# A change to a kernel

A Trainium2 kernel in raw Bass. Each change is traced through the code before it is run; then its result is given, and at the end why.

## The inputs

From the reference program:

~~~python
D_MODEL = 1024
BATCH = 1
SEQ = 512
DEPTH = 1
MIX_W = 1024
CONV_K = 3
CONV_GROUPS = 8
N_HEADS = 16
HEAD_DIM = 64
N_KV = 4
HPG = N_HEADS // N_KV
KV_W = N_KV * HEAD_DIM
L_CMP = 32
STRIDE_CMP = 16
CMP_HIDDEN = 128
L_SEL = 64
N_SEL_BLOCKS = 16
WINDOW = 512
Q_BLOCK = 16
CHUNK = 128
GM_GROUPS = 8
GM_GW = MIX_W // GM_GROUPS
N_BRANCH = 3
EPS = 1e-6
NEG = -1e30
A_OFF = 0
A_COLS = 4 * MIX_W
B_OFF = A_OFF + A_COLS
B_COLS = 2 * MIX_W + 6 * KV_W + 3 * N_HEADS
C_OFF = B_OFF + B_COLS
C_COLS = 3 * MIX_W
G_OFF = C_OFF + C_COLS
G_COLS = N_BRANCH * D_MODEL
IN_COLS = G_OFF + G_COLS
_first_inputs = first_inputs
_narrow_inputs = first_inputs
N_META = 16
BLOCK_Q = 128
SB_HEADS = 4
SP_HEADS = 4
IDX_HEADS = 8
IDX_DIM = 32
TOPK_MAX = 256
DF_HEADS = 4
N_BUCKETS = 32
MAX_DISTANCE = 128
N_BIAS_HEADS = SP_HEADS + DF_HEADS
D_FF = 2816
CONV_WIDTH = 3
NEG_INF = -1e30
SB_W = SB_HEADS * HEAD_DIM
SP_W = SP_HEADS * HEAD_DIM
DF_W = DF_HEADS * 2 * HEAD_DIM
D_IN = sum(SPLITS)
def setup_inputs(seed=0):
    out = dict(first_inputs(seed))
    for name, value in second_inputs(seed + 1).items():
        if name != "x":
            out[name + "_2"] = value
    for name, value in third_inputs(seed + 2).items():
        if name != "x":
            out[name + "_3"] = value
    return out
def setup_inputs(seed=0):
    import zlib
    import numpy as np
    out = dict(_drawn_inputs(seed))
    spreads = {}
    factors = {'lam_k1_2': 4.607,
     'norm_mix_g_3': 2.684,
     'fox_q_norm_g_3': 2.842,
     'fox_k_norm_g_3': 10.315,
     'conv_norm_g_3': 4.849,
     'conv_norm_b_3': 12.338,
     'norm_ffn_g_3': 3.605,
     'ffn_dw_b_3': 2.993}
    for name, (base, spread) in spreads.items():
        noise = np.random.default_rng([zlib.crc32(name.encode()), seed]).standard_normal(out[name].shape)
        drawn = base * np.exp(spread * noise) if base else spread * noise
        out[name] = __import__('jax').numpy.asarray(drawn.astype(out[name].dtype))
    for name, factor in factors.items():
        out[name] = (out[name] * factor).astype(out[name].dtype)
    return out
~~~

## The kernel

This version passes the check below. Parts that the changes do not touch are left out, as marked.

~~~python
import math
from contextlib import ExitStack, contextmanager
import numpy as np
import concourse.bass as bass
from concourse import mybir
F32 = mybir.dt.float32
F32R = mybir.dt.float32r
ALU = mybir.AluOpType
ACT = mybir.ActivationFunctionType
AX_X = mybir.AxisListType.X
P = 128
D = 1024
KT = D // P
S = 512
# ... lines 15 to 68 left out
    def tile(self, t, T, rows=P):
        return self.hi[0:rows, t, 0:T], self.lo[0:rows, t, 0:T]
class WeightStream:
# ... lines 72 to 85 left out
        at = first + c
# ... lines 87 to 92 left out
    def round(self, act, first, c, r=0, per=0):
        at = first + c
# ... lines 95 to 99 left out
        act.activation(self.hi[:, at % CUT, :], self.raw[:, at % RAW, :], ACT.Copy).then_inc(self.hi_done, 1)
    def rest(self, pool, first, c, r=0, per=0):
        at = first + c
# ... lines 103 to 129 left out
        cols = slice(half * w, (half + 1) * w)
# ... lines 131 to 135 left out
class Phase:
    def __init__(self, steps, tiles, act_step=None, dve_step=None, act_links=0, dve_links=0, parts=None):
        self.steps, self.tiles, self.act_step, self.dve_step, self.parts = steps, tiles, act_step, dve_step, parts
        self.act_links, self.dve_links, self.cuts = act_links, dve_links, 0 if parts is None else 1
        self.per_step = sum((ks + KT - 1) // KT for _, ks, _ in tiles)
# ... lines 141 to 143 left out
def project_phases(nc, ws, phases, n, w, unroll, scratch=()):
    for number, ph in enumerate(phases):
        ph.first = ws.take(ph.per_step * ph.steps)
        ph.per = ph.per_step * unroll
        ph.base = sum(e.steps for e in phases[:number])
        ph.act_base = sum(e.steps * e.act_links for e in phases[:number])
        ph.dve_base = sum(e.steps * (e.dve_links + e.cuts) for e in phases[:number])
        assert ph.per % CUT == 0 or ph.steps <= 2 * unroll
        assert number == 0 or phases[number - 1].steps % unroll == 0
        assert ph.parts is None or number == len(phases) - 1
    with stage(nc, "act_done", "step_done", "act_link", "dve_link", "rest_done") as (sems, sbuf, psum, begin):
# ... lines 155 to 169 left out
        def _(pool):
            for ph in phases:
                def ahead(r, count, _):
                    at = Round(ph.first, r, ph.per)
                    for u in range(count):
                        for c in range(u * ph.per_step, (u + 1) * ph.per_step):
                            ws.rest(pool, *at.args(c + AHEAD))
                        if ph.parts is not None:
# ... lines 178 to 183 left out
        def _(pe):
            for ph in phases:
                def multiply(r, count, start):
                    at = Round(ph.first, r, ph.per)
                    for u in range(count):
# ... lines 189 to 191 left out
                        for j, (source, ks, rows) in enumerate(ph.tiles):
# ... lines 193 to 203 left out
        def _(act):
            for ph in phases:
                def finish(r, count, start):
                    at = Round(ph.first, r, ph.per)
                    for u in range(count):
# ... lines 209 to 211 left out
                        if ph.act_step is not None:
                            act.wait_ge(ws.used, ph.first + (i + 1) * ph.per_step)
                            chain = Chain(act, act_link, ph.act_base + i * ph.act_links)
                            last = ph.act_step(act, chain, i, lambda j: out_of(u, j), {k: v[:, u] for k, v in tmp.items()})
                            last.then_inc(step_done if ph.dve_step is None else act_done, 1)
                            assert chain.n == ph.act_links
                rounds(act, ph.steps, unroll, finish)
        if any(ph.dve_step is not None for ph in phases):
            @block.vector
            def _(dve):
                for ph in phases:
                    def finish(r, count, start):
                        for u in range(count):
                            i = r * unroll + u
                            if ph.act_step is not None:
# ... lines 227 to 229 left out
                            if ph.parts is not None and not start:
                                dve.wait_ge(rest_done, (r - 1) * unroll + u + 1)
                            chain = Chain(dve, dve_link, ph.dve_base + i * (ph.dve_links + ph.cuts))
                            last = ph.dve_step(dve, chain, i, lambda j: out_of(u, j), {k: v[:, u] for k, v in tmp.items()})
                            if ph.parts is not None:
# ... lines 235 to 288 left out
def rms_norm(nc, k, A, source, T, n, w, gain, shift=None, halves=None, dest=None):
    with stage(nc, "squared", "summed", "mean_done", "root_done", "scale_done", "spread", "loaded", "scaled", "full_done", "hi_done", "lo_done", "added") as (sems, sbuf, psum, begin):
# ... lines 291 to 305 left out
        def _(act):
# ... lines 307 to 312 left out
            if halves is not None:
                for t in range(KT):
                    act.wait_ge(scaled, t + 1)
                    if shift is not None:
                        act.activation(full[:, t % 4, :], full[:, t % 4, :], ACT.Identity, bias=shift(t)).then_inc(full_done, 1)
                        act.wait_ge(full_done, t + 1)
                    act.activation(halves.hi[:, t, 0:T], full[:, t % 4, :], ACT.Copy).then_inc(hi_done, 1)
        @block.gpsimd
        def _(pool):
            if halves is not None:
# ... lines 323 to 345 left out
        def _(dve):
# ... lines 347 to 353 left out
            dve.reciprocal(scale[:, 0], scale[:, 1]).then_inc(scale_done, 1)
# ... lines 355 to 358 left out
            for t in range(KT):
                if halves is not None and t >= 4:
# ... lines 361 to 366 left out
                if dest is not None:
# ... lines 368 to 373 left out
            if dest is None:
# ... lines 375 to 401 left out
def paced(*spans):
    marks = []
    for lane, (weights, begin, end) in enumerate(spans):
        at, total = 0.0, sum(weights)
# ... lines 406 to 413 left out
        for _ in program:
# ... lines 415 to 433 left out
    def __init__(self, at, opens, closes, ks, products, act=None, dve=None, store=None, act_after=0, dve_after=0):
        self.at, self.opens, self.closes, self.ks, self.products = at, opens, closes, ks, products
        self.act, self.dve, self.store, self.act_after, self.dve_after = act, dve, store, act_after, dve_after
class Dense(Lane):
    def __init__(self, sem, psum, ws, units, chunks):
# ... lines 439 to 443 left out
        self.slots = sum(unit.ks for unit in units) + 1
        self.weights = [1] * self.slots
        assert sum(len(unit.opens) for unit in units) == chunks == sum(unit.closes for unit in units)
# ... lines 447 to 452 left out
        for u, unit in enumerate(units):
            before = self.takes[u - 2] if u >= 2 else 0
            self.takes.append(before + (unit.act is not None) + (unit.dve is not None))
# ... lines 456 to 459 left out
    def turn(self, k, unit):
# ... lines 461 to 472 left out
    def sp(self, sp):
        def finish(u):
            if self.units[u].store is not None:
# ... lines 476 to 478 left out
        for u, unit in enumerate(self.units):
            for k in range(unit.ks):
                if self.turn(k, unit):
# ... lines 482 to 490 left out
    def pool(self, pool):
        for u, unit in enumerate(self.units):
            for k in range(unit.ks):
                if self.turn(k, unit):
# ... lines 495 to 500 left out
    def pe(self, pe):
        for u, unit in enumerate(self.units):
# ... lines 503 to 516 left out
    def act(self, act):
        def finish(u):
            if self.units[u].act is not None:
# ... lines 520 to 522 left out
        for u, unit in enumerate(self.units):
            for k in range(unit.ks):
                if self.turn(k, unit):
# ... lines 526 to 534 left out
    def dve(self, dve):
        def finish(u):
            if self.units[u].dve is not None:
# ... lines 538 to 540 left out
        for u, unit in enumerate(self.units):
# ... lines 542 to 551 left out
def feature_units(ws, at, source, n, w, act=None, dve=None, store=None, ready=None, act_after=0, dve_after=0):
    def unit(half):
        cols = slice(half * w, (half + 1) * w)
        def products(pe, slot, k, acc):
            block = slice(k * P, (k + 1) * P)
            x_hi, x_lo = source(k)
            if ready is not None and half == 0:
# ... lines 559 to 561 left out
        def taker(take):
            return None if take is None else lambda eng, acc: take(eng, half, acc[:, 0:w])
# ... lines 564 to 569 left out
        rows = min(P, tok - t * P)
        cols = slice(t * P, t * P + rows)
# ... lines 572 to 582 left out
class HeadNorm(Lane):
    def __init__(self, sem, sbuf, psum, k, A, heads, dim, n, w, rows=P, gains=None):
        self.k, self.A, self.heads, self.dim, self.n, self.w, self.rows, self.gains = k, A, heads, dim, n, w, rows, gains
# ... lines 586 to 596 left out
        self.weights = [1] * self.slots
# ... lines 598 to 600 left out
        rows = self.A["rows_of_halves" if self.per == 2 else "rows_of_tiles"]
        sp.dma_start(self.to_rows[:, :], rows[0:self.groups, 0:len(self.heads) * P]).then_inc(self.loaded, 16)
        yield
    def act(self, act):
        for i, (tile, _) in enumerate(self.heads):
# ... lines 606 to 635 left out
    def dve(self, dve):
        for _ in self.heads:
# ... lines 638 to 643 left out
        dve.reciprocal(self.scale[:, 0], self.scale[:, 1]).then_inc(self.inverted, 1)
        yield
        if self.gains is not None:
            dve.wait_ge(*self.gains)
        yield
        for i, (tile, gain) in enumerate(self.heads):
            dve.wait_ge(self.spread, i + 1)
            dve.scalar_tensor_tensor(self.flat(tile), self.flat(tile), gain, self.wide[0:self.rows, :, 0:self.w], ALU.mult, ALU.mult
                                     ).then_inc(self.done, 1)
            yield
class Part:
    def __init__(self, q, keys, table, values, gate=None, extra=None, penalty=None):
        self.q, self.keys, self.table, self.values = q, keys, table, values
        self.gate, self.extra, self.penalty = gate, extra, penalty
        self.nq, self.nk = q.shape[1], keys.shape[1]
        self.blocks = [(c, min(P, self.nk - c)) for c in range(0, self.nk, P)]
class PairAttend(Lane):
    ITEMS, TURN, WEIGH = 4, 3, 4
    def __init__(self, sem, sbuf, psum, k, groups, wide, longest, tables=None, score_sets=1):
        self.k, self.groups, self.tables, self.sets, self.longest = k, groups, tables, score_sets, longest
        self.items, self.of = [], []
        for g, (members, out) in enumerate(groups):
            for m, item in enumerate(members):
                self.items.append(item)
# ... lines 668 to 674 stand in the diff
        self.scores_ready, self.max_ready, self.exp_done = sem("scores_ready"), sem("max_ready"), sem("exp_done")
        self.row_inverted, self.weights_ready, self.turned = sem("row_inverted"), sem("weights_ready"), sem("turned")
        self.turned_read, self.weighted, self.out_read = sem("turned_read"), sem("weighted"), sem("out_read")
        self.biased, self.first_weighed, self.built = sem("biased"), sem("first_weighed"), sem("built")
        self.probs = sbuf("probs", [P, 2 * self.ITEMS, longest])
        self.bias_sum = sbuf("bias_sum", [P, longest]) if self.penalties_to[N] else None
        self.probs_t = sbuf("probs_t", [P, 4, 512])
        self.low = sbuf("low", [P, 2 * self.ITEMS, 1])
        self.row_sum = sbuf("row_sum", [P, 2 * self.ITEMS, 1])
        self.row_inv = sbuf("row_inv", [P, 2 * self.ITEMS, 1])
        self.scores = psum("scores", [P, 2 * score_sets, 1024 if wide else 512])
        self.turn = psum("turn", [P, 512])
# ... lines 687 to 692 stand in the diff
        return self.scores[0:self.items[i][m].nq, 2 * (i % self.sets) + m, c:e]
    def pool(self, pool):
        if self.tables is not None:
            build, firsts = self.tables
            for s in range(self.slots):
                if s == 0:
                    build(pool, 0).then_inc(self.built, 1)
                if s >= 1 and s - 1 in firsts and firsts.index(s - 1) + 1 < len(firsts):
                    n = firsts.index(s - 1) + 1
                    if n >= 2:
                        pool.wait_ge(self.max_ready, 2 * firsts[n - 1])
                    build(pool, n).then_inc(self.built, 1)
                yield
    def pe(self, pe):
        N = len(self.items)
        def scores(i):
            a, b, _ = self.items[i]
            if i >= self.sets:
                pe.wait_ge(self.max_ready, 2 * (i - self.sets + 1))
            pieces = [(c, min(a.nk, c + 512)) for c in range(0, a.nk, 512)]
            for c, e in pieces:
                for m, part in ((0, a), (1, b)):
                    last = pe.matmul(self.score_at(i, m, c, e), part.q, part.keys[:, c:e], start=True, stop=part.extra is None)
                    if e == a.nk and part.extra is None:
                        last.then_inc(self.scores_ready, 1)
            if a.extra is not None:
                for c, e in pieces:
                    for m, part in ((0, a), (1, b)):
                        last = pe.matmul(self.score_at(i, m, c, e), part.extra[0][:, 0:part.nq], part.extra[1][:, c:e], start=False, stop=True)
                        if e == a.nk:
                            last.then_inc(self.scores_ready, 1)
        def turn(i, m):
            part, n = self.items[i][m], self.turns_to[i] + m
# ... lines 726 to 734 stand in the diff
            g, opens, closes = self.of[i]
            pe.wait_ge(self.turned_read, self.turns_to[i + 1])
            if opens and g >= 1:
                pe.wait_ge(self.out_read, g)
            for n, (c, kb) in enumerate(a.blocks):
                for m, part in ((0, a), (1, b))[:1 if joined else 2]:
                    rows = slice(0, P) if joined else slice(m * HD, (m + 1) * HD)
                    last = pe.matmul(self.out_acc[rows, 0:part.nq], part.values[n], self.probs_t[0:kb, 2 * (i % 2) + m, n * part.nq:(n + 1) * part.nq],
                                     start=opens and n == 0, stop=closes and n == len(a.blocks) - 1)
            last.then_inc(self.weighted, 1)
        for s in range(self.slots):
            turns = s - self.TURN if 0 <= s - self.TURN < N else None
            if s < N:
                scores(s)
            if turns is not None:
# ... lines 750 to 765 stand in the diff
                at, table = self.place(i, m), part.table
                if part.penalty is not None:
                    if n_biased >= 1:
                        dve.wait_ge(self.max_ready, 2 * i + m)
                    n_biased += 1
                    dve.tensor_tensor(self.bias_sum[0:part.nq, 0:part.nk], part.table, part.penalty, ALU.add).then_inc(self.biased, 1)
                    dve.wait_ge(self.biased, n_biased)
                    table = self.bias_sum[0:part.nq, 0:part.nk]
                if self.tables is not None and m == 0 and i in self.tables[1]:
                    dve.wait_ge(self.built, self.tables[1].index(i) + 1)
                dve.wait_ge(self.scores_ready, 2 * i + m + 1)
                if m == 0 and i >= self.ITEMS:
                    dve.wait_ge(self.turned, self.turns_to[i - self.ITEMS + 1])
                dve.tensor_tensor_reduce(self.probs[0:part.nq, at, 0:part.nk], self.score_at(i, m, 0, part.nk), table,
                                         1.0, 3e38, ALU.add, ALU.min, self.low[0:part.nq, at, :]).then_inc(self.max_ready, 1)
        def share(i):
# ... lines 782 to 788 stand in the diff
                dve.wait_ge(self.first_weighed, done // 2 + 1)
                dve.scalar_tensor_tensor(rows[0], rows[0], inv[0], rows[1], ALU.mult, ALU.add).then_inc(self.weights_ready, 1)
            else:
                for m, part in ((0, a), (1, b)):
                    gated = () if part.gate is None else (ALU.mult,)
                    dve.tensor_scalar(rows[m], rows[m], inv[m], part.gate, ALU.mult, *gated).then_inc(self.weights_ready, 1)
        for s in range(self.slots):
            if s < N:
                lowest(s)
            if 1 <= s < N + 1:
                invert(s - 1)
                share(s - 1)
            yield
    def act(self, act):
        N = len(self.items)
        def exponential(i, m):
            part, at = self.items[i][m], self.place(i, m)
            rows = self.probs[0:part.nq, at, 0:part.nk]
            act.wait_ge(self.max_ready, 2 * i + m + 1)
            act.activation(rows, rows, ACT.Exp, bias=self.low[0:part.nq, at, :], scale=-1.0,
                           accum_out=self.row_sum[0:part.nq, at, :]).then_inc(self.exp_done, 1)
        def read_turned(i, m):
            part, n = self.items[i][m], self.turns_to[i] + m
            act.wait_ge(self.turned, n + 1)
# ... lines 813 to 818 stand in the diff
            last = act.activation(to[0:rows, 0:len(full) * part.nq], self.turn[0:rows, 0:len(full) * part.nq], ACT.Copy)
            for b, (c, kb) in enumerate(rest, len(full)):
                cols = slice(b * part.nq, (b + 1) * part.nq)
                last = act.activation(to[0:kb, cols], self.turn[0:kb, cols], ACT.Copy)
            last.then_inc(self.turned_read, 1)
        for s in range(self.slots):
            turns = s - self.TURN if 0 <= s - self.TURN < N else None
            done = s - self.WEIGH - 1
            if done >= 0 and self.of[done][2]:
                g = self.of[done][0]
                out = self.groups[g][1]
                act.wait_ge(self.weighted, done + 1)
                act.activation(out, self.out_acc[:, 0:out.shape[1]], ACT.Copy).then_inc(self.out_read, 1)
            if turns is not None:
# ... lines 833 to 839 stand in the diff
            yield
def tiles_of(buffer, n, w, offset=0):
    return lambda t: buffer[:, t, offset:offset + n * w]
def tile_at(buffer, i, n, w, offset=0):
    return buffer[:, bass.ds(i, 1), offset:offset + n * w].rearrange("p a (n w) -> p (a n) w", n=n)
def merge(nc, k, ws, h, branches, merged, n, w, opens=True, out=None):
    def phase(number, y, ks, rows, bias_at):
        first, last = opens and number == 0, number == len(branches) - 1
        def gate(act, chain, i, acc, tmp):
            bias = 0.0 if bias_at is None else k.vec[:, bass.ds(bias_at + i, 1)]
            return act.activation(tmp["gate"], acc(0), ACT.Sigmoid, bias=bias)
        def combine(dve, chain, i, acc, tmp):
            if first:
                return dve.tensor_tensor(tile_at(merged, i, n, w), tmp["gate"], acc(1), ALU.mult)
            chain.link(dve.tensor_tensor(tmp["gate"], tmp["gate"], acc(1), ALU.mult))
            return dve.tensor_tensor(tile_at(merged, i, n, w), tile_at(merged, i, n, w), tmp["gate"], ALU.add)
        parts = None
        if out is not None and last:
            parts = (lambda i, tmp, u: tile_at(merged, i, n, w), lambda i: tile_at(out.hi, i, n, w), lambda i: tile_at(out.lo, i, n, w))
        return Phase(KT, [(h, KT, P), (y, ks, rows)], gate, combine, dve_links=0 if first else 1, parts=parts)
    phases = [phase(number, *branch) for number, branch in enumerate(branches)]
    project_phases(nc, ws, phases, n, w, 4 if n == 1 else 2, scratch=[("gate", [n, w])])
def feed_forward(nc, k, ws, conv_w, conv_b, h, x, off, n, w):
    T, U = n * w, 2
    with ExitStack() as ctx:
# ... lines 865 to 867 left out
        with stage(nc, "gate_copied", "conv_done", "silu_done", "step_done", "dve_link", "rest_done") as (sems, sbuf, psum, begin):
# ... lines 869 to 907 left out
            def _(act):
                def finish(r, count, start):
                    at = Round(first, r, per)
                    for u in range(count):
# ... lines 912 to 915 left out
                        act.activation(gate_pad[:, u, 2:2 + T].rearrange("p (n w) -> p n w", n=n), acc[:, u, 0, :, 0:w],
                                       ACT.Copy).then_inc(gate_copied, 1)
# ... lines 918 to 948 left out
def copies(dest, n, w, scale=1.0, at=0):
    return lambda act, chain, i, acc, tmp: act.activation(tile_at(dest, i + at, n, w), acc(0), ACT.Copy, scale=scale)
class Opening(Lane):
# ... lines 952 to 971 left out
        self.weights = [1] * self.slots
# ... lines 973 to 1025 left out
        for _ in range(KT + 1):
# ... lines 1027 to 1058 left out
    def dve(self, dve):
# ... lines 1060 to 1071 left out
        dve.reciprocal(self.scale[:, 0], self.scale[:, 1]).then_inc(self.inverted, 1)
# ... lines 1073 to 1076 left out
        b_ada = self.k.col("b_ada")
        dve.tensor_tensor(ada[:, 0:2 * KT], ada[:, 0:2 * KT], b_ada[:, 0:2 * KT], ALU.add).then_inc(self.ada_done, 1)
        dve.wait_ge(self.ada_done, 1)
        dve.scalar_tensor_tensor(ada[:, KT:2 * KT], ada[:, KT:2 * KT], 1.0, self.k.col("g_pre"), ALU.add, ALU.mult).then_inc(self.ada_done, 1)
# ... lines 1081 to 1105 left out
class GateScale(Lane):
# ... lines 1107 to 1109 left out
        self.weights = [1] * self.slots
# ... lines 1111 to 1116 left out
    def dve(self, dve):
# ... lines 1118 to 1124 left out
        dve.tensor_tensor(ada[:, 2 * KT:], ada[:, 2 * KT:], o.k.col("b_ada")[:, 2 * KT:], ALU.add).then_inc(self.gate_done, 1)
        dve.wait_ge(self.gate_done, 1)
        dve.tensor_tensor(ada[:, 2 * KT:], ada[:, 2 * KT:], o.k.col("g_post"), ALU.mult).then_inc(self.gate_done, 1)
        yield
def conv_mixer(nc, k, ws, h, y):
    cw, cb = k.at("conv_w"), k.at("conv_b")
    def ahead(act, chain, i, acc, tmp):
        act.activation(tmp["xin"], acc(2), ACT.Copy)
# ... lines 1133 to 1193 left out
class SiluCut(Lane):
# ... lines 1195 to 1199 left out
        self.weights = [1] * self.slots
    def act(self, act):
        for t in range(KT + 1):
            if t < KT:
                act.activation(self.z[:, t, :], self.z[:, t, :], ACT.Silu).then_inc(self.opened, 1)
            if t >= 1:
                act.wait_ge(self.full_done, t)
                act.activation(self.out.hi[:, t - 1, :], self.o[:, t - 1, :], ACT.Copy).then_inc(self.hi_done, 1)
# ... lines 1208 to 1228 left out
def gated_units(k, ws, at, h, source, gate, merged, i, opens, link, links, bias=None, ready=None):
# ... lines 1230 to 1237 left out
    return (feature_units(ws, at, h, 1, S, act=open_gate, act_after=3)
            + feature_units(ws, at + 1, source, 1, S, dve=combine, dve_after=1, ready=ready))
def sparse_mixer(nc, k, A, ws, b, const, halves, h, branch, merged):
# ... lines 1241 to 1243 left out
    with ExitStack() as ctx:
# ... lines 1245 to 1248 left out
        with nc.sbuf_tensor(f"kv_cmp_{nc.next_id()}", [P, 2 * NKV, S], F32) as kv:
            def query(i):
                return lambda act, piece, acc: act.activation(q[:, i, :], acc, ACT.Copy, scale=Q_SCALE)
# ... lines 1252 to 1255 left out
            def first_half(i):
                return lambda act, piece, acc: spread(lambda out, a: act.activation(out, a, ACT.Copy), i, 0, acc)
# ... lines 1258 to 1275 left out
        project(nc, ws, NKV, [(h, KT, P)], 1, S,
                lambda act, chain, i, acc, tmp: split(lambda out, a: act.activation(out, a, ACT.Copy), i, 0, acc),
                lambda dve, chain, i, acc, tmp: split(dve.tensor_copy, i, 1, acc), unroll=4)
        def take(act, t, rows, p, acc):
            if p < 2:
                return act.activation(v_tok[0:rows, t, p * 2 * P:(p + 1) * 2 * P], acc, ACT.Copy)
# ... lines 1282 to 1288 left out
        with phase(nc) as (sem, sbuf_of, psum):
# ... lines 1290 to 1325 left out
            def keep(i):
                return lambda act, piece, acc: act.activation(z[:, i, :], acc, ACT.Copy)
# ... lines 1328 to 1341 left out
class Mix(Lane):
# ... lines 1343 to 1354 left out
        self.weights = [0.1] + [1] * self.chunks + [2] * self.chunks + [1] * (KT + 1)
# ... lines 1356 to 1370 left out
        for _ in range(1 + self.chunks):
# ... lines 1372 to 1376 left out
    def dve(self, dve):
# ... lines 1378 to 1387 left out
        for t in range(self.chunks):
            tile = self.v_tok[:, t, :]
            dve.wait_ge(self.root_done, t + 1)
            chain.add(dve.reciprocal(self.root[:, t, 0:1], self.root[:, t, 1:2]))
# ... lines 1392 to 1400 left out
        for _ in range(1 + 2 * self.chunks):
# ... lines 1402 to 1416 left out
        self.weights = [1] * self.slots
# ... lines 1418 to 1425 left out
def gmlp_mixer(nc, k, A, ws, h, y):
    chunks, pairs = S // P, MIX // (2 * P)
    with phase(nc) as (sem, sbuf, psum):
# ... lines 1429 to 1446 left out
        dense.weights = [0.5] * (values_of * KT) + [1] * (dense.slots - values_of * KT)
        mix = Mix(sem, sbuf, psum, A, v_tok, lambda dve, t: dense.wait_unit(dve, values_of - chunks + t))
        def both(dve, i):
# ... lines 1450 to 1454 left out
        gated = Gated(sem, tiles, lambda i: opened[:, i % 2, :], both)
# ... lines 1456 to 1487 left out
class Stick(Lane):
    def __init__(self, sem, sbuf, psum, k, A, qm, fm, v_tok):
        self.k, self.A, self.qm, self.fm, self.v_tok = k, A, qm, fm, v_tok
        self.units = [(head, half) for head in range(4) for half in range(N2)]
        self.kbs = {half: [kb for kb in reversed(range(QT2)) if kb * P < (half + 1) * W2] for half in range(N2)}
        self.steps = [(u, head, half, kb) for u, (head, half) in enumerate(self.units) for kb in self.kbs[half]]
        self.U = len(self.units)
        self.of_unit = [[i for i, step in enumerate(self.steps) if step[0] == u] for u in range(self.U)] + [[]]
        self.spans_to = [sum(len(self.spans(v)) for v in range(u)) for u in range(self.U + 1)]
        self.steps_to = [sum(len(self.of_unit[v]) for v in range(u)) for u in range(self.U + 1)]
        self.cum_of = {half: [n for n in range(1, len(kbs) - 1) if len(kbs) < QT2 or n >= 2] for half, kbs in self.kbs.items()}
        self.cums_to = [sum(len(self.cum_of[half]) for _, half in self.units[:u]) for u in range(self.U + 1)]
        self.loaded, self.hidden = sem("loaded"), sem("hidden")
        self.scores_ready, self.masked_done, self.abs_done = sem("scores_ready"), sem("masked_done"), sem("abs_done")
        self.exp_done, self.log_done, self.relu_done, self.soft_done = sem("exp_done"), sem("log_done"), sem("relu_done"), sem("soft_done")
# ... lines 1503 to 1505 left out
        self.before = sbuf("before", list(A["before"].shape))
# ... lines 1507 to 1515 left out
        self.slots = len(self.of_unit[0]) + 1 + sum(n + 2 for n in self.long) + 1
        self.weights = [1] * self.slots
    def window(self, half, kb):
        c = half * W2 - kb * P + 256
# ... lines 1520 to 1529 left out
    def pe(self, pe):
        def score(i):
            u, head, half, kb = self.steps[i]
# ... lines 1533 to 1535 left out
            pe.matmul(self.scores[0:ROWS2[kb], i % 2, 0:W2], self.fm[rows, SB_K + head // 2, kb * P:kb * P + ROWS2[kb]],
                      self.qm[rows, SB_Q + head // 2, half * W2:(half + 1) * W2], start=True, stop=True).then_inc(self.scores_ready, 1)
        def add_up(i):
            u, head, half, kb = self.steps[i]
            r, blocks = ROWS2[kb], self.kbs[half]
            n = blocks.index(kb)
# ... lines 1542 to 1547 left out
            else:
                above = [(ROWS2[kb], self.soft[0:ROWS2[kb], kb, :]) for kb in blocks[:n]]
            for j, (rows, part) in enumerate(above):
                pe.matmul(self.sums[0:r, 0:W2], self.k.ones[0:rows, 0:r], part, start=j == 0, stop=False)
            pe.matmul(self.sums[0:r, 0:W2], self.k.later[0:r, 0:r], self.soft[0:r, kb, :], start=not above, stop=True).then_inc(self.sums_ready, 1)
        def weigh(u):
# ... lines 1554 to 1558 left out
            for i in self.of_unit[u]:
                kb = self.steps[i][3]
                last = pe.matmul(self.out[base:base + HD, 0:W2], self.v_tok[0:ROWS2[kb], kb, SB_V + head * HD:SB_V + (head + 1) * HD],
                                 self.masked[0:ROWS2[kb], u % 2, kb, :], start=i == self.of_unit[u][0], stop=i == self.of_unit[u][-1])
# ... lines 1563 to 1580 left out
    def pool(self, pool):
        for _ in range(len(self.of_unit[0]) + 1):
            yield
        for u in range(self.U):
            half = self.units[u][1]
            blocks, first = self.kbs[half], self.steps_to[u]
            for j, n in enumerate(self.cum_of[half]):
                pool.wait_ge(self.soft_done, first + n + 1)
                total = self.cum[:, (n + 1) % 2, :]
                if j == 0:
                    if u >= 1:
                        pool.wait_ge(self.sums_ready, first)
                    ins = pool.tensor_tensor(total, self.soft[:, blocks[n - 1], :], self.soft[:, blocks[n], :], ALU.add)
                    if n == 2:
                        ins.then_inc(self.cum_part, 1)
                        pool.wait_ge(self.cum_part, u // N2 + 1)
                        rest = ROWS2[blocks[0]]
                        ins = pool.tensor_tensor(total[0:rest, :], total[0:rest, :], self.soft[0:rest, blocks[0], :], ALU.add)
                else:
                    pool.wait_ge(self.cum_done, self.cums_to[u] + j)
                    ins = pool.tensor_tensor(total, self.cum[:, n % 2, :], self.soft[:, blocks[n], :], ALU.add)
# ... lines 1602 to 1606 left out
    def act(self, act):
        scale = HD ** -0.5
        def size(i):
            u, head, half, kb = self.steps[i]
            r = ROWS2[kb]
# ... lines 1612 to 1614 left out
            act.activation(self.log_part[0:r, u % 2, kb, :], self.scores[0:r, i % 2, 0:W2], ACT.Abs, scale=scale).then_inc(self.abs_done, 1)
        def exps(u):
            act.wait_ge(self.abs_done, self.steps_to[u + 1])
            for r, span in self.spans(u):
                part = self.log_part[0:r, u % 2, span, :]
                act.activation(part, part, ACT.Exp, scale=-1.0).then_inc(self.exp_done, 1)
        def logs(u):
            act.wait_ge(self.exp_done, self.spans_to[u + 1])
# ... lines 1623 to 1630 left out
        def copy_out(u):
# ... lines 1632 to 1634 left out
            act.activation(self.qm[rows, SB_Q + head // 2, half * W2:(half + 1) * W2], self.out[rows, 0:W2], ACT.Copy).then_inc(self.out_copied, 1)
# ... lines 1636 to 1657 left out
    def dve(self, dve):
        scale = HD ** -0.5
        def mask(i):
            u, head, half, kb = self.steps[i]
            r = ROWS2[kb]
# ... lines 1663 to 1665 left out
            dve.scalar_tensor_tensor(self.masked[0:r, u % 2, kb, :], self.scores[0:r, i % 2, 0:W2], scale, self.hide[0:r, self.window(half, kb)],
                                     ALU.mult, ALU.add).then_inc(self.masked_done, 1)
        def soften(u):
# ... lines 1669 to 1671 left out
            for n, (r, span) in enumerate(self.spans(u)):
# ... lines 1673 to 1676 left out
            for i in self.of_unit[u]:
                _, head, half, kb = self.steps[i]
                r = ROWS2[kb]
                dve.tensor_tensor(self.soft[0:r, kb, :], self.soft[0:r, kb, :], self.before[0:r, self.window(half, kb)],
                                  ALU.mult).then_inc(self.soft_done, 1)
        def exponent(i):
            u, head, half, kb = self.steps[i]
            r = ROWS2[kb]
            dve.wait_ge(self.sums_ready, i + 1)
            dve.tensor_tensor(self.masked[0:r, u % 2, kb, :], self.masked[0:r, u % 2, kb, :], self.sums[0:r, 0:W2],
# ... lines 1687 to 1705 left out
class TopKeys(Lane):
    def __init__(self, sem, sbuf, psum, k, fm, penalty):
# ... lines 1708 to 1722 left out
        self.weights = [1]
        for blocks in self.pairs:
            self.weights += [1] * len(self.jobs_of(blocks)) + [1] + [4] * self.rounds + [1]
# ... lines 1726 to 1728 left out
    def jobs_of(self, blocks):
        return [i for i, job in enumerate(self.jobs) if job[0] in blocks]
    def pe(self, pe):
        for t in range(QT2):
            last = pe.transpose(self.dots[0:ROWS2[t], 0, t * 8:(t + 1) * 8], self.fm[32:40, IX_K, t * P:t * P + ROWS2[t]], self.k.ident[32:40, 32:40])
        last.then_inc(self.weights_turned, 1)
        yield
        for number, blocks in enumerate(self.pairs):
            for i in self.jobs_of(blocks):
# ... lines 1738 to 1749 left out
    def act(self, act):
        act.wait_ge(self.weights_turned, 1)
        full = QT2 - 1
        act.activation(self.w_tok[:, 0:full, :], self.dots[:, 0, 0:full * 8].rearrange("p (t j) -> p t j", j=8), ACT.Copy).then_inc(self.weights_copied, 1)
        act.activation(self.w_tok[0:ROWS2[full], full, :], self.dots[0:ROWS2[full], 0, full * 8:QT2 * 8], ACT.Copy).then_inc(self.weights_copied, 1)
        for copy in range(1, 4):
            act.activation(self.fm[copy * 32:copy * 32 + 32, IX_K, :], self.fm[0:32, IX_K, :], ACT.Copy).then_inc(self.spread, 1)
        yield
        for number, blocks in enumerate(self.pairs):
            for i in self.jobs_of(blocks):
# ... lines 1760 to 1767 left out
    def dve(self, dve):
        chains = [Chain(dve, link) for link in self.links]
        yield
        for number, blocks in enumerate(self.pairs):
            t0 = blocks[0]
            def part(t, extra=0):
                return self.scores[0:ROWS2[t], t - t0, 0:self.keys_of(t) + extra]
            for i in self.jobs_of(blocks):
# ... lines 1776 to 1790 left out
            dve.wait_ge(self.added, self.jobs_of(blocks)[-1] + 1)
            for t in blocks:
# ... lines 1793 to 1796 left out
            for n in range(self.rounds):
                for t in blocks:
                    chains[t - t0].after()
                    chains[t - t0].add(dve.max(self.tops[0:ROWS2[t], t - t0, :], part(t, 8)))
                if n == self.full_rounds:
                    for t in blocks:
                        chains[t - t0].after()
                        chains[t - t0].add(dve.memset(self.tops[0:ROWS2[t], t - t0, self.rest:8], PAD))
                for t in blocks:
# ... lines 1806 to 1808 left out
            for t in blocks:
# ... lines 1810 to 1812 left out
class BiasTables(Lane):
    def __init__(self, sem, sbuf, psum, k, A, scratch, table, neg_lam, q_sp, q_df, subln):
# ... lines 1815 to 1829 left out
        self.turn = psum("turn", [P, 2, 512])
        self.slots = 13
        self.weights = [1] * self.slots
# ... lines 1833 to 1847 left out
    def pe(self, pe):
        pe.wait_ge(self.lam_ready, 1)
        pe.matmul(self.turn[:, 0, 0:2], self.k.ones, self.prod[:, :], start=True, stop=True).then_inc(self.lam_summed, 1)
# ... lines 1851 to 1853 left out
        for i, (a, e) in enumerate(self.row_parts):
            pe.matmul(self.turn[0:8, i, 0:e - a], self.by_bucket[:, :], self.bucket[:, a:e], start=True, stop=True).then_inc(self.rows_ready, 1)
# ... lines 1856 to 1858 left out
        for head in range(8):
# ... lines 1860 to 1864 left out
            for i in range(2):
                last = pe.matmul(self.turn[:, i, 0:TAB // 2], self.k.mirror, self.flipped[:, head % 2, i * TAB // 2:(i + 1) * TAB // 2],
# ... lines 1867 to 1869 left out
    def act(self, act):
        act.wait_ge(self.lam_summed, 1)
        act.activation(self.lam_e[:, :], self.turn[:, 0, 0:2], ACT.Exp).then_inc(self.lam_exp, 1)
        yield
        for i, (a, e) in enumerate(self.row_parts):
            act.wait_ge(self.rows_ready, i + 1)
            act.activation(self.bias_rows[:, a:e], self.turn[0:8, i, 0:e - a], ACT.Copy).then_inc(self.rows_copied, 1)
# ... lines 1877 to 1879 left out
        for head in range(8):
            act.wait_ge(self.turned, head + 1)
            act.activation(self.table[:, head, :].rearrange("p (a b) -> p a b", a=2), self.turn[:, :, 0:TAB // 2], ACT.Copy).then_inc(self.turned_copied, 1)
            yield
    def dve(self, dve):
        lam = self.k.col("lam")
        dve.tensor_tensor(self.prod[:, :], lam[:, 0:2], lam[:, 2:4], ALU.mult).then_inc(self.lam_ready, 1)
        dve.tensor_scalar(self.q_sp, self.k.col("q_norm_sp"), Q_SCALE, None, ALU.mult).then_inc(self.scaled, 1)
        dve.tensor_scalar(self.q_df, self.k.col("q_norm_df"), Q_SCALE, None, ALU.mult).then_inc(self.scaled, 1)
        dve.tensor_scalar(self.subln, self.k.col("subln_df"), 1.0 - LAM_INIT, None, ALU.mult).then_inc(self.scaled, 1)
# ... lines 1890 to 1895 left out
class GateStore:
# ... lines 1897 to 1902 left out
    def units(self, ws, at, h):
        c, ring = self.chunks, self.RING
        self.chunks += 1
        def act(act, half, acc):
            if half == 0 and c >= ring:
                act.wait_ge(self.stored[c % ring], 16 * (c // ring))
            return act.activation(self.tiles[:, c % ring, half * self.w:(half + 1) * self.w], acc, ACT.Copy)
        def store(sp):
            sp.dma_start(self.gates[self.first + c], self.tiles[:, c % ring, :]).then_inc(self.stored[c % ring], 16)
        return feature_units(ws, at, h, self.n, self.w, act=act, store=store)
# ... lines 1913 to 1920 left out
        self.slots, self.weights = 1, [1]
# ... lines 1922 to 1924 left out
class Cut(Lane):
# ... lines 1926 to 1929 left out
        self.weights = [1] * self.slots
    def act(self, act):
        for full, hi, lo, wait in self.tiles:
            if wait is not None:
                act.wait_ge(*wait)
            act.activation(hi, full, ACT.Copy).then_inc(self.hi_done, 1)
            yield
    def dve(self, dve):
        yield
        for i, (full, hi, lo, _) in enumerate(self.tiles):
# ... lines 1940 to 1945 left out
        for i, (full, hi, lo, _) in enumerate(self.tiles):
# ... lines 1947 to 1950 left out
class Merge(Lane):
# ... lines 1952 to 1962 left out
        self.weights = [1] * self.slots
# ... lines 1964 to 2014 left out
    def act(self, act):
# ... lines 2016 to 2021 left out
        def cut(i):
            act.wait_ge(self.full_done, (i + 1) * self.n)
            act.activation(self.out.hi[:, i, :], self.full[:, i % 2], ACT.Copy).then_inc(self.hi_done, 1)
# ... lines 2025 to 2064 left out
def second_attention(nc, k, A, ws, h, qm, subln, scratch):
    n, w = N2, W2
    with ExitStack() as ctx:
# ... lines 2068 to 2097 left out
        with phase(nc) as (sem, sbuf, psum):
# ... lines 2099 to 2102 left out
            norm = HeadNorm(sem, sbuf, psum, k, A, [(queries(SP_Q + i), small[:, 1:2]) for i in range(2)] + [(tiles(SP_K + i), k.col("k_norm_sp")) for i in range(2)]
# ... lines 2104 to 2107 left out
        for t in range(QT2):
            nq, nk = ROWS2[t], min((t + 1) * P, T2)
# ... lines 2110 to 2174 left out
    at = np.concatenate([[0], np.cumsum(widths)])
    part = lambda i: w[:, at[i]:at[i + 1]]
# ... lines 2177 to 2201 left out
        self.weights = [1] * self.slots
# ... lines 2203 to 2226 left out
        self.weights = [1] * self.slots
# ... lines 2228 to 2257 left out
class Hgrn(Lane):
# ... lines 2259 to 2274 left out
        self.last = sbuf("last", [P, 2, CHUNKS])
# ... lines 2276 to 2278 left out
        self.update = psum("update", [P, 2, 512])
        self.out = psum("out", [P, 512])
        self.slots = HG * (len(LEVELS) + 1) + 1
        self.weights = [4, 1, 1, 2, 1, 3, 1] * HG + [4]
# ... lines 2283 to 2287 left out
    def pe(self, pe):
# ... lines 2289 to 2303 left out
        def turn(head):
# ... lines 2305 to 2343 left out
    def act(self, act):
        NL = len(LEVELS)
        def copy_out(head):
            act.wait_ge(self.out_ready, head + 1)
            act.activation(self.hq[0:HG_V, head, :], self.out[0:HG_V, :], ACT.Copy).then_inc(self.out_copied, 1)
        for head in range(HG):
# ... lines 2350 to 2356 left out
            for l in range(NL):
# ... lines 2358 to 2365 left out
                if l == 3:
# ... lines 2367 to 2369 left out
                    act.activation(self.kd_tok[:, :, :], self.turn_acc[:, :, :], ACT.Copy).then_inc(self.turned_copied, 1)
# ... lines 2371 to 2458 left out
class ConvNorm(Lane):
# ... lines 2460 to 2467 left out
        self.weights = [1] * self.slots
# ... lines 2469 to 2497 left out
    def dve(self, dve):
# ... lines 2499 to 2511 left out
        dve.reciprocal(self.scale[:, 0, :], self.scale[:, 1, :]).then_inc(self.inverted, 1)
# ... lines 2513 to 2518 left out
class ForgetSums(Lane):
    def __init__(self, sem, sbuf, k, A, ff, sums, rows, gain):
        self.k, self.A, self.ff, self.sums, self.rows, self.gain = k, A, ff, sums, rows, gain
# ... lines 2522 to 2526 left out
        self.weights = [1] * self.slots
# ... lines 2528 to 2543 left out
    def dve(self, dve):
        dve.tensor_scalar(self.gain, self.k.col("fox_q_norm"), Q_SCALE, None, ALU.mult).then_inc(self.scaled, 1)
# ... lines 2546 to 2563 left out
        self.weights = [1] * self.slots
# ... lines 2565 to 2570 left out
class PackedMerge(Lane):
# ... lines 2572 to 2583 left out
        self.weights = [1] * self.slots
    def blocks(self):
# ... lines 2586 to 2631 left out
    def act(self, act):
# ... lines 2633 to 2638 left out
        def cut(i):
            act.wait_ge(self.full_done, i + 1)
            act.activation(self.out.hi[:, i, :], self.full[:, i % 2], ACT.Copy).then_inc(self.hi_done, 1)
# ... lines 2642 to 2676 left out
def third_mixer(nc, k, A, ws, b, halves, gates):
# ... lines 2678 to 2680 left out
    with ExitStack() as ctx:
# ... lines 2682 to 2721 left out
        with phase(nc) as (sem, sbuf, psum):
# ... lines 2723 to 2730 left out
            head_norm = HeadNorm(sem, sbuf, psum, k, A, [(hq[0:HG_V, head, :], k.col("hgrn_norm")[0:HG_V]) for head in range(HG)], HG_V, 1, S, rows=HG_V)
            conv_norm = ConvNorm(sem, sbuf, psum, k, conv)
            def both(dve, head):
                dve.wait_ge(head_norm.done, head + 1)
                dense.wait_unit(dve, head)
            gated = GateHeads(sem, hq, silu, both)
# ... lines 2737 to 2790 left out
    at = np.concatenate([[0], np.cumsum(widths)])
    part = lambda i: w[:, at[i]:at[i + 1]]
# ... lines 2793 to 2807 left out
class Consts:
# ... lines 2809 to 2812 left out
    def col(self, name):
# ... lines 2814 to 2831 left out
        k.ones, k.ident, k.mirror, k.later = c("ones"), c("ident"), c("mirror"), c("later")
# ... lines 2833 to 2853 left out
def tiled(w, cols=P):
# ... lines 2855 to 2874 left out
    at = 0
# ... lines 2876 to 2923 left out
    places, parts, at = {}, [], 0
# ... lines 2925 to 2953 left out
    cols = lambda a, n: w[:, a:a + n]
# ... lines 2955 to 2987 left out
~~~

## The check

Each version is built for the chip and then run in the instruction-level simulator with its race detector on. The run must end, and the outputs must be finite and agree with the reference within bounds. A version can fail by a data race, a semaphore race, a deadlock, NaN or inf, wrong values, a read of memory that it has not written, or a refusal by the build. The simulator fills memory that was never written with NaN and refuses most reads of bytes that still belong to an earlier tile. The race detector takes semaphore waits and drains, with what follows from them, as order. Queue order serves between TensorE's matmuls and transposes, except in the row-tile case below; on another engine it does not order a compute instruction's write after an earlier compute instruction's read, whatever the distance. It also counts as data races, when nothing orders them, two engines on one PSUM bank and 32-partition quadrant, reads included; two matmuls from different row tiles of one tiling mode into one bank and quadrant; and two Pool instructions in which different Q7 cores both read or both write the same 16 partitions, the cores being counted from each operand's start partition. A wait on an engine's compute instruction covers its earlier compute instructions. Most reads of SBUF or PSUM bytes last written under another tensor's name are refused, padding included.

## Change 1, to the kernel above

~~~diff
--- before.py
+++ after.py
@@ -668,7 +668,8 @@
                 self.of.append((g, m == 0, m == len(members) - 1))
         N = len(self.items)
         self.last_of = [max(i for i in range(N) if self.of[i][0] == g) for g in range(len(groups))]
-        turns = [1 if joined else 2 for _, _, joined in self.items]
+        self.at_once = [not joined and 2 * len(a.blocks) * a.nq <= 512 and len(set(kb for _, kb in a.blocks)) == 1 for a, _, joined in self.items]
+        turns = [1 if joined or once else 2 for (_, _, joined), once in zip(self.items, self.at_once)]
         self.turns_to = [sum(turns[:i]) for i in range(N + 1)]
         self.penalties_to = [sum(part.penalty is not None for a, b, _ in self.items[:i] for part in (a, b)) for i in range(N + 1)]
         self.joined_to = [sum(joined for _, _, joined in self.items[:i]) for i in range(N + 1)]
@@ -687,6 +688,8 @@
         self.out_acc = psum("out_acc", [P, 512])
         self.slots = N + self.WEIGH + 1
         self.weights = [item[0].nk for item in self.items] + [P] * (self.WEIGH + 1)
+    def two_turns(self, i):
+        return self.turns_to[i + 1] - self.turns_to[i] == 2
     def place(self, i, m):
         return 2 * (i % self.ITEMS) + m
     def score_at(self, i, m, c, e):
@@ -726,9 +729,11 @@
             pe.wait_ge(self.weights_ready, n + 1)
             if n >= 1:
                 pe.wait_ge(self.turned_read, n)
-            for b, (c, kb) in enumerate(part.blocks):
-                last = pe.transpose(self.turn[0:kb, b * part.nq:(b + 1) * part.nq], self.probs[0:part.nq, self.place(i, m), c:c + kb],
-                                    self.k.ident[0:part.nq, 0:part.nq])
+            for both in range(2 if self.at_once[i] else 1):
+                for b, (c, kb) in enumerate(part.blocks):
+                    col = (both * len(part.blocks) + b) * part.nq
+                    last = pe.transpose(self.turn[0:kb, col:col + part.nq], self.probs[0:part.nq, self.place(i, m + both), c:c + kb],
+                                        self.k.ident[0:part.nq, 0:part.nq])
             last.then_inc(self.turned, 1)
         def weigh(i):
             a, b, joined = self.items[i]
@@ -750,16 +755,15 @@
                 turn(turns, 0)
             if 0 <= s - self.WEIGH < N:
                 weigh(s - self.WEIGH)
-            if turns is not None and not self.items[turns][2]:
+            if turns is not None and self.two_turns(turns):
                 turn(turns, 1)
             yield
     def dve(self, dve):
         N = len(self.items)
         def invert(i):
-            for m in range(2):
-                nq, at = self.items[i][m].nq, self.place(i, m)
-                dve.wait_ge(self.exp_done, 2 * i + m + 1)
-                dve.reciprocal(self.row_inv[0:nq, at, :], self.row_sum[0:nq, at, :]).then_inc(self.row_inverted, 1)
+            nq, at = self.items[i][0].nq, self.place(i, 0)
+            dve.wait_ge(self.exp_done, 2 * i + 2)
+            dve.reciprocal(self.row_inv[0:nq, at:at + 2, 0], self.row_sum[0:nq, at:at + 2, 0]).then_inc(self.row_inverted, 1)
         def lowest(i):
             n_biased = self.penalties_to[i]
             for m, part in ((0, self.items[i][0]), (1, self.items[i][1])):
@@ -782,7 +786,7 @@
             a, b, joined = self.items[i]
             rows = [self.probs[0:part.nq, self.place(i, m), 0:part.nk] for m, part in ((0, a), (1, b))]
             inv = [self.row_inv[0:part.nq, self.place(i, m), :] for m, part in ((0, a), (1, b))]
-            dve.wait_ge(self.row_inverted, 2 * i + 2)
+            dve.wait_ge(self.row_inverted, i + 1)
             if joined:
                 done = 2 * self.joined_to[i]
                 dve.tensor_scalar(rows[1], rows[1], inv[1], b.gate, ALU.mult, ALU.mult).then_inc(self.first_weighed, 1)
@@ -813,6 +817,11 @@
             if m == 0 and i >= 2:
                 act.wait_ge(self.weighted, i - 1)
             rows = part.blocks[0][1]
+            if self.at_once[i]:
+                cols = len(part.blocks) * part.nq
+                act.activation(self.probs_t[0:rows, 2 * (i % 2):2 * (i % 2) + 2, 0:cols], self.turn[0:rows, 0:2 * cols].rearrange("p (m c) -> p m c", m=2),
+                               ACT.Copy).then_inc(self.turned_read, 1)
+                return
             full = [b for b in part.blocks if b[1] == rows]
             rest = part.blocks[len(full):]
             to = self.probs_t[:, 2 * (i % 2) + m, :]
@@ -833,7 +842,7 @@
                 read_turned(turns, 0)
             if s < N:
                 exponential(s, 0)
-            if turns is not None and not self.items[turns][2]:
+            if turns is not None and self.two_turns(turns):
                 read_turned(turns, 1)
             if s < N:
                 exponential(s, 1)
~~~

### Trace

1. The hunks, in order.
 - Constructor: adds `at_once`; `turns` becomes 1 for joined or at_once items, so `turns_to` changes.
 - New method `two_turns`.
 - PE `turn`: an at_once item transposes both members into PSUM `turn`, at columns `(both * len(part.blocks) + b) * part.nq`, with one `turned` increment.
 - PE loop: the second turn depends on `two_turns`.
 - DVE `invert`: one reciprocal over `at:at + 2` of `row_sum` and `row_inv`, and one `row_inverted` increment per item.
 - `share`: waits `row_inverted` for `i + 1`.
 - ACT `read_turned`: one activation moves both halves into two slots of `probs_t`, with one `turned_read` increment.
 - ACT loop: the second read depends on `two_turns`.

2. Which items are at_once? The test needs `not joined`, `2 * len(a.blocks) * a.nq <= 512` and equal block sizes. In `second_attention` the loop has `nq, nk = ROWS2[t], min((t + 1) * P, T2)`. For t = 0 with nq = 128 and nk = 128 there is one block and 256 columns. For t = 1 there are two blocks and 512 columns. At t = 2 it is 768, so not. Item construction is left out there, but unjoined pairs at small t, or pairs with a single key block, qualify. The new path only has an effect with such items.

3. PSUM `turn` is [P, 512] fp32, one bank. At the maximum, two blocks of 128 for two members, the last col is 3·128 = 384 and the slice ends at 512. That fits. The transposes are fp32, each at its own columns, and nothing accumulates. This place is closed.

4. The ACT copy: `self.turn[0:rows, 0:2 * cols].rearrange("p (m c) -> p m c", m=2)` gives [rows, 2, cols], and the output `self.probs_t[0:rows, 2*(i%2):2*(i%2)+2, 0:cols]` has the same shape. `rows` is the common block size, so every row read was written by a transpose. `weigh` reads `2 * (i % 2) + m` at `n * part.nq`, which matches. Reuse two items later is guarded by `act.wait_ge(self.weighted, i - 1)`, taken since m == 0. Closed.

5. The reciprocal: the indices `at` and `at + 1` are `place(i, 0)` and `place(i, 1)`, since place is 2·(i%4)+m. Both sums come from ACT's `accum_out`, and `exp_done` of 2i + 2 covers both. `share` waits `row_inverted` for i + 1, one increment per item. For i = 0: wait exp_done 2, increment to 1, wait 1. For i = 5: exp_done 12, increment to 6, wait 6. Closed.

6. `turned` and `turned_read`. PE increments `turned` once per turn, and ACT waits `n + 1` with `n = turns_to[i] + m`. For at_once items, n steps by 1 and the increment steps by 1. `weigh` waits `turned_read` for `turns_to[i + 1]`. DVE's reuse of `probs` waits `turned` for `turns_to[i - ITEMS + 1]`, and the single increment follows the last transpose of both members. These agree.

7. `weights_ready`. PE still has `pe.wait_ge(self.weights_ready, n + 1)`, with n counted in turns. DVE's unjoined branch is unchanged: `for m, part in ((0, a), (1, b))` with `dve.tensor_scalar(rows[m], ...).then_inc(self.weights_ready, 1)`, two increments per item. Formerly turns and increments matched: two per unjoined item, one per joined item. Now an at_once item has one turn but two increments. Item 0: PE waits for 1, then transposes `place(0, 0)` and `place(0, 1)`; the second is complete only at 2. Item 1: PE waits for 2, which item 0 alone supplies, while its data need 4. Does another wait close this?

8. Test the other PE waits. At slot s, PE runs `scores(s)` first, which waits `max_ready` for 2·(s − sets + 1) when s >= sets, that is `lowest(s − sets)`. DVE per slot runs `lowest(s)`, then `invert(s-1)` and `share(s-1)`, so `share(s-3)` precedes `lowest(s-1)`. The turn at slot s is item s − 3. With `score_sets=1`, a wait on `lowest(s-1)` covers the earlier `share(s-3)`, as a wait on an engine's compute instruction covers its earlier compute instructions. So in middle slots with one set the weak threshold happens to be covered: item 0 is turned at slot 3 after `lowest(2)`, which follows `share(0)`. The suspicion of step 7 on item 0 closes for that setting. With two sets the wait is on `lowest(s-2)`, which precedes `share(s-3)` and covers nothing of it.

9. The tail has no such cover even with one set. For s = N, N + 1, N + 2, `if s < N: scores(s)` is false. The last `max_ready` wait of PE was at slot N − 1, on `lowest(N-2)`. DVE runs `share(N-3)` after that, in its slot N − 2. Take N = 4, all at_once: at slot 4, item 1 has n = 1 and waits `weights_ready` 2, both from item 0. At slot 6, item 3 has n = 3 and waits 4, supplied by items 0 and 1; it needs 8.

10. Could PE learn of `share(N-3)` through ACT? `turn` waits `turned_read` for n, the read of item N − 4 in ACT's slot N − 1. Before it ACT ran `exponential(N-2, 1)`, which waited `max_ready` for `lowest(N-2)`. That again precedes `share(N-3)` on DVE. `out_read` comes from ACT still earlier in that same slot, since the output copy stands before the read. `weigh(N-4)` runs after the turn on PE, so its waits come too late for it. No order reaches `share(N-3)`, so PE's transpose reads `probs[.., place(N-3, 0 or 1), ..]` while DVE's `tensor_scalar` writes it.

11. A mixture changes nothing. With two at_once items first and then joined ones, increments are 2, 4, 5, 6, … and waits are 1, 2, 3, 4, …: every item after the first at_once one is short, by two in the end. The last joined item, turned at slot N + 2, is satisfied by the share of an item two earlier. Its `probs` place is written by its own share without order to PE.

12. Deadlock: every changed threshold is lower than or equal to the increments that arrive, so no wait starves. Semaphore race: `weights_ready` is raised by DVE alone, so no other engine can meet the wait. Values might also be wrong, since un-normalised rows could be transposed, but the unordered write and read is met first by the race detector, on every schedule. Forecast: a data race on `probs` between the Vector engine's scaling and TensorE's transpose.

Verdict before the run: it fails with a data race (chance of passing: 4 in 100).

### Result

The version failed with a data race.

~~~text
RaceCondition: Single-core race (core 0)
READ(probs_1611) without proper synchronization with prior op WRITE(probs_1611) which is DVE instruction #98, but this READ is only synchronized with DVE instructions through #97.
Prior Instruction I-4198 : DVE TensorScalarPtr out=[dt.float32@probs_1611_set+512:[[4096, 128], [1, 31]]] in=[dt.float32@probs_1611_set+512:[[4096, 128], [1, 31]], dt.float32@row_inv_1615_set+1:[[8, 128], [1, 1]], dt.float32@gates_986_set+3:[[192, 128], [1, 1]]] op0=AluOpType.mult reverse0=False op1=AluOpType.mult reverse1=False apply_transpose=False is_tensor_scalar_addr=False is_scalar_tensor_tensor=False is_tensor_tensor_scan=False negate_second_output=False  update:S[weights_ready_1603]++1
Current Instruction I-1715 :  PE Matmult out=[dt.float32@turn_1617_set+128:[[512, 31], [1, 128]]] in=[dt.float32@const_set+128:[[1217, 128], [1, 128]], dt.float32@probs_1611_set+512:[[4096, 128], [1, 31]]] start_tensor_calc=True stop_tensor_calc=True is_transpose=True tile_size=(128, 32) tile_position=(0, 0)  update:S[turned_1604]++1
~~~

## Trying a fix

Step 7 found this. The transpose into `turn_1617_set+128` (`both` = 1) reads `probs_1611_set+512` (place 1), while its wait reaches only DVE #97. The scaling is #98, the member's own `weights_ready` increment. The threshold must count increments per item, including the second for `at_once`.

~~~diff
--- before.py
+++ after.py
@@ -727,5 +727,5 @@
         def turn(i, m):
             part, n = self.items[i][m], self.turns_to[i] + m
-            pe.wait_ge(self.weights_ready, n + 1)
+            pe.wait_ge(self.weights_ready, 2 * i - self.joined_to[i] + m + 1 + self.at_once[i])
             if n >= 1:
                 pe.wait_ge(self.turned_read, n)
~~~

Before item i, `share` has raised `weights_ready` by 2 * i - `joined_to[i]`. The new threshold adds one for a joined item, both for an `at_once` item, and m + 1 otherwise, so each transpose follows its scaling. It never exceeds the increments of `share(i)`, which DVE runs in slot i + 1, before PE needs them in slot i + 3, so no deadlock should follow. The remaining risk is a hidden fault in left-out item construction, such as members of unequal size. Chance of passing: 93 in 100.

The patched version passed the check.

The run confirms that the one changed wait removes the reported race and that no other fault showed in the check. It was not run on a chip. The patch cures the fault: an at_once turn waits for both increments, other turns for their own member's. The only order beyond need is that member 0's transposes in an at_once turn also wait for member 1's scaling. The merged transposes, copy and reciprocal stay, and nothing is given up. The count could also be mended in `share`, by raising `weights_ready` once for an at_once item, on its second scaling; that was not run.

## Why change 1 failed

The rule is that a wait for at least a count orders the instructions whose increments it must have counted, with what is ordered before them, and not a later increment's instruction. It comes from the message and the code. Before the change `turns` had the same counts as the `weights_ready` increments, so `pe.wait_ge(self.weights_ready, n + 1)` was exact.

A chip would be exposed too: the Trainium skill's architecture page says engines run in parallel and synchronize only through semaphores. PE could transpose unscaled rows; not run.

The trace in hindsight. Step 7 decided it: one turn against two increments, "the second is complete only at 2". Recounted, these hold: 2·3·128 = 768 in step 2; for N = 4 in step 9, item 3 waits for 4 and needs 8; the shortfall of two in step 11. Step 8 closed item 0 only for one score set in middle slots. The message shows member 1 at place 1 unprotected, so the failing lane likely has two sets, or so few items that slot 3 issues no scores; the printed lines leave this open. Steps 2, 9 and 11 rested on item lists that are left out; the 31-key block settles that at_once items exist. The patched version kept the merged turn and needed only a recounted threshold.

To carry over. When a change merges two consumer steps into one, recount every semaphore whose threshold used the consumer's step number against the increments its producer still makes, and check that this wait, or another order, covers every operand the merged step reads.
